# A change to a kernel

A Trainium2 kernel in Tile. Each change is traced through the code before it is run; then its result is given, and at the end why.

## The inputs

From the reference program:

~~~python
D_MODEL = 1024
BATCH = 1
SEQ = 128
DEPTH = 2
DEC_BATCH = 1
DEC_SEQ = 256
PAST_LEN = 128
GRID_W = 64
Q_BLOCK = 128
ROPE_BASE = 10000.0
EPS = 1e-6
A_HEADS = 4
A_KV_HEADS = 2
A_HEAD_DIM = 64
B_HEADS = 4
B_KEY_DIM = 32
B_VAL_DIM = 64
B_GATE_RANK = 16
B_GATE_NORM = 16.0
B_CHUNK = 64
C_HEADS = 4
C_HEAD_DIM = 32
D_HEADS = 4
D_NOPE_DIM = 64
D_ROPE_DIM = 32
D_V_DIM = 64
D_Q_RANK = 192
D_KV_RANK = 128
N_BRANCH = 4
BRANCH_WIDTH = 256
D_FF = 2816
CONV_W = 3
kernel_name = 'hybrid_diffusion_prefix_trunk_step'
~~~

The reference program's inputs, by name, type and shape:

~~~text
x_prompt: float32 [1, 128, 1024]
x_sample: float32 [1, 256, 1024]
c: float32 [1, 1024]
cache_a_k: float32 [1, 2, 128, 2, 64]
cache_a_v: float32 [1, 2, 128, 2, 64]
state_b_fwd: float32 [1, 2, 4, 32, 64]
state_b_bwd: float32 [1, 2, 4, 32, 64]
cache_c_k: float32 [1, 2, 128, 4, 2, 32]
cache_c_v: float32 [1, 2, 128, 4, 64]
cache_d_ckv: float32 [1, 2, 128, 128]
cache_d_krope: float32 [1, 2, 128, 32]
c_ctx: float32 [1024]
w_mod: float32 [2, 1024, 6144]
b_mod: float32 [2, 6144]
norm1_g: float32 [2, 1024]
norm2_g: float32 [2, 1024]
w_in: float32 [2, 1024, 6528]
a_qnorm_g: float32 [2, 64]
a_knorm_g: float32 [2, 64]
b_gate_w_fwd: float32 [2, 16, 128]
b_gate_b_fwd: float32 [2, 128]
b_gate_w_bwd: float32 [2, 16, 128]
b_gate_b_bwd: float32 [2, 128]
b_onorm_g: float32 [2, 64]
c_lq1: float32 [2, 32]
c_lk1: float32 [2, 32]
c_lq2: float32 [2, 32]
c_lk2: float32 [2, 32]
c_onorm_g: float32 [2, 64]
d_qnorm_g: float32 [2, 192]
d_w_uq: float32 [2, 192, 384]
d_kvnorm_g: float32 [2, 128]
d_w_ukv: float32 [2, 128, 512]
w_branch: float32 [2, 4, 256, 1024]
w_out: float32 [2, 1024, 1024]
w_ffu: float32 [2, 1024, 2816]
w_ffg: float32 [2, 1024, 2816]
conv_w: float32 [2, 3, 2816]
conv_b: float32 [2, 2816]
w_ffd: float32 [2, 2816, 1024]
final_g: float32 [1024]
~~~

## The kernel

This version passes the check below. Parts that the changes do not touch are left out, as marked.

~~~python
import math
from collections import deque
import numpy as np
import concourse.bass as bass
from concourse import mybir
from concourse._compat import with_exitstack
F32 = mybir.dt.float32
F32R = mybir.dt.float32r
I32 = mybir.dt.int32
U8 = mybir.dt.uint8
AF = mybir.ActivationFunctionType
ALU = mybir.AluOpType
AX = mybir.AxisListType
PSUM = bass.MemoryType.PSUM
L = 2
NT = 384
EPS = 1e-6
NF = 22
FD = (8, 7, 7)
SEG = ((0, 128), (128, 384))
CS0 = dict(ident=(0, 128), ones=(128, 128), sel=(256, 2), cvec=(258, 16))
NCS0 = 274
CST = dict(trif=(0, 128), trib=(128, 128), bd=(256, 256), cos_a=(512, 128), sin_a=(640, 128), cos_c=(768, 64),
           sin_c=(832, 64), eye2=(896, 32))
NCST = 928
VEC = dict(n1=(0, 8), n2=(8, 8), bmod=(16, 96), cw=(112, 66), cb=(178, 22), fg=(200, 8))
NVEC = 208
GAN = dict(ga=(0, 128), gb=(128, 64), gc=(192, 64), gdq=(256, 192), gdk=(448, 128), lqk=(576, 128), avc=(704, 128))
NGAN = 832
PKD = dict(uq0=(0, 384), uq1=(384, 384), ukv=(768, 512))
PKE = dict(sf=(0, 256), sb=(256, 256), gw=(512, 256))
NPKD, NPKE = 1280, 768
NMSK = 128 + 5 * 32
FK = 3
NU = NT + 2
RC = (0.6127977038364543, -2.043313830363309, 1.8766171890415242)
BACKLOG = 2500.0
class Clock:
    def __init__(self):
        self.t = dict(P=0.0, V=0.0, S=0.0, G=0.0)
        self.ready, self.touch, self.slots = {}, {}, {}
        self.mark = 0.0
# ... lines 43 to 58 left out
    def note(self, eng, fn, args, kw):
        aps = [(k, v) for k, v in list(enumerate(args)) + list(kw.items()) if isinstance(v, bass.AP)]
        if not aps:
            return
# ... lines 63 to 82 left out
    def __init__(self, clk, key, eng):
        self.clk, self.key, self.eng = clk, key, eng
    def __getattr__(self, fn):
        f = getattr(self.eng, fn)
        def go(*args, **kw):
            self.clk.note(self.key, fn, args, kw)
            return f(*args, **kw)
        return go
class Chain:
    def __init__(self, clk):
        self.clk, self.q, self.ready, self.cond = clk, deque(), 0.0, None
    def can(self):
        t = self.clk.t
        return (bool(self.q) and (self.cond is None or self.cond()) and self.ready <= t["P"]
                and max(t["V"], t["S"]) <= t["P"] + BACKLOG)
    def step(self, done):
        name, gen = self.q[0]
        self.clk.mark = 0.0
        try:
            self.cond = next(gen)
        except StopIteration:
            self.cond = None
            done.add(name)
            self.q.popleft()
        self.ready = self.clk.mark
@with_exitstack
def trunk_kernel(es, tc, a, o):
    nc = tc.nc
    clk = Clock()
    V, S, G, PE = (Engine(clk, k, e) for k, e in zip("VSGP", (nc.vector, nc.scalar, nc.gpsimd, nc.tensor)))
    prog, units = [], []
    def plan(us, fn):
        units.extend(us)
        prog.append(fn)
    cp = es.enter_context(tc.tile_pool(name="cp", bufs=1))
    wp = es.enter_context(tc.tile_pool(name="wp", bufs=1))
    ps = es.enter_context(tc.tile_pool(name="ps", bufs=1, space=PSUM))
    wk = es.enter_context(tc.tile_pool(name="wk", bufs=1))
    dp = es.enter_context(tc.tile_pool(name="dp", bufs=1, space=bass.MemoryType.DRAM))
    def T(pool, shape, tag, dt=F32, bufs=1):
        return pool.tile(shape, dt, tag=tag, name=tag, bufs=bufs)
    NB = dict(d=3, m=4, x=1)
    live = {k: [] for k in NB}
    held = set()
    def ptile(tag, hold=False):
        t = ps.tile([128, 512], F32, tag=tag, name=tag, bufs=NB[tag])
        lv = live[tag]
        if len(lv) >= NB[tag]:
            free = [n for n in lv if n not in held] or lv
            old = min(free, key=lambda n: clk.touch.get(n, 0.0))
            lv.remove(old)
            clk.slots[t.name] = clk.touch.get(old, 0.0)
        lv.append(t.name)
        if hold:
            held.add(t.name)
        return t
    def dtile():
        return ptile("d")
    def mtile(hold=False):
        return ptile("m", hold)
    def drop(t):
        held.discard(t.name)
    cs0 = T(cp, [128, NCS0], "cs0")
    cst = T(cp, [128, NCST], "cst")
    msk = T(cp, [128, NMSK], "msk", U8)
    uu = [(T(cp, [128, NU], f"hh{k}", F32R), T(cp, [128, NU], f"hl{k}", F32R)) for k in range(8)]
    hh = [u[:, :NT] for u, _ in uu]
    hl = [u[:, :NT] for _, u in uu]
    hx = [(hh[k], hl[k]) for k in range(8)]
    sums = T(cp, [128, NT], "sums")
    vec = [T(cp, [128, NVEC], f"vec{l}") for l in range(L)]
    modT = [T(cp, [128, 48, 2], f"mod{l}") for l in range(L)]
    cact = T(cp, [128, 8, 32], "cact")
    xd = T(dp, [128, 8 * NT], "xd")
    def view(t, lay, name):
        s, n = lay[name]
        return t[:, s:s + n]
    def C(name):
        return view(cs0, CS0, name) if name in CS0 else view(cst, CST, name)
    def VV(l, name):
        return view(vec[l], VEC, name)
    ident = C("ident")
    xs = [None] * 8
    def xtile(k):
        xs[k] = T(cp, [128, NT], "xs", bufs=8)
        return xs[k]
    RB, HB, AHEAD = 3, 3, 2
    raw, wh, wl = {}, {}, {}
    st = dict(dma=0, conv=0, use=0)
    def issue_dma():
        i = st["dma"]
        src, n = units[i]
        t = T(wp, [128, 1280], "raw", bufs=RB)
        nc.sync.dma_start(t[:, :n], src)
        raw[i] = t
        st["dma"] += 1
    def prefetch():
        while st["dma"] < len(units) and len(raw) < RB:
            issue_dma()
    def issue_conv():
        i = st["conv"]
        n = units[i][1]
        prefetch()
        h = T(wp, [128, 1280], "wh", F32R, bufs=HB)
        lo = T(wp, [128, 1280], "wl", F32R, bufs=HB)
        S.copy(h[:, :n], raw[i][:, :n])
        sub(lo[:, :n], raw[i][:, :n], h[:, :n].bitcast(F32))
        wh[i], wl[i] = h, lo
        raw.pop(i)
        st["conv"] += 1
        prefetch()
    def getw(ahead=AHEAD):
        i = st["use"]
        st["use"] += 1
        while st["conv"] <= min(i + ahead, len(units) - 1):
            issue_conv()
        return wh.pop(i), wl.pop(i)
    def mul(out, x, y):
        V.tensor_tensor(out, x, y, op=ALU.mult)
    def add(out, x, y):
        V.tensor_tensor(out, x, y, op=ALU.add)
    def sub(out, x, y):
        V.tensor_tensor(out, x, y, op=ALU.subtract)
    def mm(out, lhsT, rhs, start, stop):
        PE.matmul(out, lhsT=lhsT, rhs=rhs, start=start, stop=stop)
    def fm(out, w, col, xv, first=True, last=True):
        h, lo = w
        n = len(xv)
        for i, (xh, xl) in enumerate(xv):
            c = slice(col + 128 * i, col + 128 * i + 128)
            mm(out, h[:, c], xh, first and i == 0, False)
            mm(out, lo[:, c], xh, False, False)
            mm(out, h[:, c], xl, False, last and i == n - 1)
            if i % 3 == 2 and i < n - 1:
                yield
    def tmaj(out, w, col, n, k, t, start, stop):
        h, lo = w
        tk = slice(128 * t, 128 * t + 128)
        mm(out, hh[k][:, tk], h[:, col:col + n], start, False)
        mm(out, hl[k][:, tk], h[:, col:col + n], False, False)
        mm(out, hh[k][:, tk], lo[:, col:col + n], False, stop)
    def rsqrt(y, x, t, u):
        def prod(f, c):
            if f is None:
                V.tensor_scalar(u, x, c, None, op0=ALU.mult)
            elif t.free_size() <= 4:
                for i in range(t.free_size()):
                    V.scalar_tensor_tensor(t[:, i], y[:, i], u[:, i], y[:, i], op0=ALU.mult, op1=ALU.mult)
            else:
                mul(t, y, y)
                mul(t, t, u)
        V.tensor_scalar(t.bitcast(I32), x.bitcast(I32), 1, None, op0=ALU.logical_shift_right)
        prod(None, RC[0])
        V.tensor_scalar(y.bitcast(I32), t.bitcast(I32), -1.0, float(0x5F3759DF), op0=ALU.mult, op1=ALU.add)
        prod(y, None)
        V.scalar_tensor_tensor(t, t, RC[1], t, op0=ALU.add, op1=ALU.mult)
        prod(None, -0.5)
        V.scalar_tensor_tensor(y, t, RC[2], y, op0=ALU.add, op1=ALU.mult)
        prod(y, None)
        V.scalar_tensor_tensor(y, t, 1.5, y, op0=ALU.add, op1=ALU.mult)
    cm = {"fin": deque()}
    chains = [Chain(clk), Chain(clk)]
    done = set()
    def pump():
        for c in chains:
            if c.can():
                c.step(done)
    def finish(name):
        while name not in done:
            tgt = next(c for c in chains if any(n == name for n, _ in c.q))
            for c in chains:
                if c is not tgt and c.can():
                    c.step(done)
            assert tgt.cond is None or tgt.cond()
            tgt.step(done)
    def dense(gen):
        for _ in gen:
            pump()
    def split(h, lo, src):
        S.copy(h, src)
        sub(lo, src, h.bitcast(F32))
    def mod_setup():
        cv = C("cvec").rearrange("p (k m) -> p k m", k=8)
        th = T(wk, [128, 8, 2], "th0")
        V.memset(cact, 0.0)
        S.activation(th, cv, AF.Tanh, scale=0.5)
        V.scalar_tensor_tensor(th, th, 1.0, cv, op0=ALU.add, op1=ALU.mult)
        V.tensor_scalar(cact[:, :, 0:2], th, 0.5, None, op0=ALU.mult)
    def mod_fix(l, g, c0, c1):
        d = modT[l][:, 8 * g + c0:8 * g + c1]
        if g in (1, 4):
            n = VV(l, "n1" if g == 1 else "n2")[:, c0:c1].unsqueeze(2).to_broadcast([128, c1 - c0, 2])
            V.scalar_tensor_tensor(d, d, 1.0, n, op0=ALU.add, op1=ALU.mult)
        if g == 2:
            V.tensor_scalar(d, d, 0.5, None, op0=ALU.mult)
    def mod_stream(l, groups, slots):
        box, todo = {}, [(g, k) for g in groups for k in range(8)]
        def load():
            n = len(box.setdefault("q", [])) + box.get("n", 0)
            if n < len(todo):
                g, k = todo[n]
                t = slots(n)
                nc.sync.dma_start(t, a["wmod"][l, 128 * k:128 * k + 128, 1024 * g:1024 * g + 1024])
                box["q"].append(t)
        def pre(depth):
            for _ in range(depth):
                load()
            return iter(())
        def part(g, k):
            if k == 0:
                box["p"] = ptile("x")
            w = box["q"].pop(0)
            box["n"] = box.get("n", 0) + 1
            for c in range(4):
                mm(box["p"][32 * c:32 * c + 32, :256], cact[:, k], w[:, 256 * c:256 * c + 256], k == 0, k == 7)
            load()
            if k == 7:
                box["sb"] = T(wk, [128, 256], "modsb")
                V.tensor_copy(box["sb"], box["p"][:, :256])
            return iter(())
        def turn(g):
            q = ptile("x")
            for i in range(2):
                PE.transpose(q[:, 128 * i:128 * i + 128], box["sb"][:, 128 * i:128 * i + 128], ident)
            src = q[:, :256].rearrange("p (q c m) -> p c q m", q=2, c=4)[:, :, :, 0:2]
            bm = VV(l, "bmod").rearrange("p (g c q m) -> p g c q m", g=6, c=4, q=2)[:, g]
            add(modT[l][:, 8 * g:8 * g + 8].rearrange("p (c q) m -> p c q m", c=4), src, bm)
            mod_fix(l, g, 0, 8)
            return iter(())
        r = [([], lambda: pre(2 if l == 0 else 4))]
        for g in groups:
            for k in range(8):
                r.append(([], lambda g=g, k=k: part(g, k)))
            r.append(([], lambda g=g: turn(g)))
        return r
    def weave(tasks, mods, every=1, skip=0):
        mods = list(mods)
        for i, (us, fn) in enumerate(tasks):
            plan(us, fn)
            if i >= skip and (i - skip) % every == 0 and mods:
                plan(*mods.pop(0))
        for m in mods:
            plan(*m)
    def sumsq(k):
        if k == 0:
            S.activation(sums, xs[k], AF.Square)
        else:
            t = T(wk, [128, 1024], "sq", bufs=2)[:, :NT]
            S.activation(t, xs[k], AF.Square)
            if k < 7:
                cm["fin"].append(lambda: add(sums, sums, t))
            else:
                cm["sq7"] = t
    def small(shape, tag):
        n = math.prod(shape)
        t = T(wk, [128, 24], tag)[:, :n]
        if len(shape) == 3:
            return t.rearrange("p (a b c) -> p a b c", a=shape[0], b=shape[1])
        return t.rearrange("p (a b) -> p a b", a=shape[0])
    def rstd_a():
        p = mtile()
        for t in range(3):
            mm(p[:, 2 * t:2 * t + 2], sums[:, 128 * t:128 * t + 128], C("ones")[:, 0:2], True, True)
        ms = small([3, 1], "rm")
        V.tensor_scalar(ms, p[:, 0:6].rearrange("p (t m) -> p t m", m=2)[:, :, 0:1], 1.0 / 1024, EPS, op0=ALU.mult, op1=ALU.add)
        cm["ms"] = ms
    def rstd_b():
        p, ms = mtile(), cm["ms"]
        for t in range(3):
            mm(p[:, 2 * t:2 * t + 2], cm["sq7"][:, 128 * t:128 * t + 128], C("ones")[:, 0:2], True, True)
        V.scalar_tensor_tensor(ms, p[:, 0:6].rearrange("p (t m) -> p t m", m=2)[:, :, 0:1], 1.0 / 1024, ms, op0=ALU.mult, op1=ALU.add)
        cm["y"] = small([3, 1], "ry")
        rsqrt(cm["y"], ms, small([3, 1], "rt"), small([3, 1], "ru"))
    def rstd_c():
        b = ptile("x")
        for t in range(3):
            mm(b[:, 128 * t:128 * t + 128], cm["y"][:, t].to_broadcast([128, 128]), ident, True, True)
        return b
    def unorm(l, k, gi, si):
        t = T(wk, [128, 1024], "sq", bufs=2)[:, :NU]
        for m, (s, e) in enumerate(SEG):
            V.tensor_scalar(t[:, s:e], xs[k][:, s:e], modT[l][:, 8 * gi + k, m:m + 1], None, op0=ALU.mult)
        V.tensor_copy(t[:, NT:NU], modT[l][:, 8 * si + k])
        uh, ul = uu[k]
        S.copy(uh, t)
        cm["fin"].append(lambda: sub(ul, t, uh.bitcast(F32)))
    def fins():
        while cm["fin"]:
            cm["fin"].popleft()()
    def u_units(l, key):
        def part(u):
            if u == 0:
                cm["up"] = [mtile(), mtile()]
            h, lo = getw(1)
            for kk in range(4):
                k = 4 * u + kk
                uh, ul = uu[k]
                for i in range(2):
                    c = slice(256 * kk + 128 * i, 256 * kk + 128 * i + 128)
                    p = cm["up"][i][:, :NU]
                    mm(p, h[:, c], uh, k == 0, False)
                    mm(p, lo[:, c], uh, False, False)
                    mm(p, h[:, c], ul, False, k == 7)
                if k == 0:
                    rstd_a()
                if k == 2:
                    rstd_b()
                    fins()
                    issue_conv()
                if k == 3:
                    cm["b"] = rstd_c()
                    cm["bs"] = T(wk, [128, NT], "tmpA")
                    S.copy(cm["bs"], cm["b"][:, :NT])
                yield
        return [([(a[key][l, u], 1024)], lambda u=u: part(u)) for u in range(2)]
    def u_evac(i, dst, scale=1.0):
        p = cm["up"][i]
        sh = T(wk, [128, 2], "ush%d" % i)
        V.tensor_scalar(sh, p[:, NT:NU], scale, None, op0=ALU.mult)
        mul(dst, p[:, :NT], cm["bs"])
        for m, (s, e) in enumerate(SEG):
            if m == i:
                V.tensor_scalar(dst[:, s:e], dst[:, s:e], scale, sh[:, m:m + 1], op0=ALU.mult, op1=ALU.add)
            else:
                S.activation(dst[:, s:e], dst[:, s:e], AF.Identity, scale=scale, bias=sh[:, m:m + 1])
    def norm_h(l, k, gi, si, b):
        t = T(wk, [128, 1024], "sq", bufs=2)[:, :NT]
        for m, (s, e) in enumerate(SEG):
            V.scalar_tensor_tensor(t[:, s:e], xs[k][:, s:e], modT[l][:, 8 * gi + k, m:m + 1], b[:, s:e], op0=ALU.mult, op1=ALU.mult)
        for m, (s, e) in enumerate(SEG):
            S.activation(hh[k][:, s:e], t[:, s:e], AF.Identity, bias=modT[l][:, 8 * si + k, m:m + 1])
        for m, (s, e) in enumerate(SEG):
            V.scalar_tensor_tensor(hl[k][:, s:e], t[:, s:e], modT[l][:, 8 * si + k, m:m + 1], hh[k][:, s:e].bitcast(F32),
                                   op0=ALU.add, op1=ALU.subtract)
    def rope(z, h, n, cos, sin, tmp):
        half = n // 4
        for t in range(2):
            zv = z[:, t].rearrange("p h (c s e) -> p h c s e", c=2, s=2)
            tv = tmp[:, t].rearrange("p h (c s e) -> p h c s e", c=2, s=2)
            sv = sin[:, n * t:n * t + n].rearrange("p (c s e) -> p c s e", c=2, s=2)
            for s in range(2):
                mul(tv[:, :, :, s], zv[:, :, :, 1 - s], sv[:, :, s].unsqueeze(1).to_broadcast([128, h, 2, half]))
        mul(z, z, cos.rearrange("p (t n) -> p t n", t=2).unsqueeze(2).to_broadcast([128, 2, h, n]))
        add(z, z, tmp)
    def headnorm(dst, src, n, gains):
        g, h = dst.shape[1:3]
        ms = small([g, h, 1], "rm")
        y = small([g, h, 1], "ry")
        t_ = small([g, h, 1], "rt")
        sq = T(wk, [128, g, h, n], "tmpA")
        S.activation(sq, src, AF.Square)
        V.tensor_reduce(ms, sq, AX.X, ALU.add)
        V.tensor_scalar(ms, ms, 1.0 / n, EPS, op0=ALU.mult, op1=ALU.add)
        rsqrt(y, ms, t_, small([g, h, 1], "ru"))
        mul(dst, src, y.to_broadcast([128, g, h, n]))
        for h0, h1, gain in gains:
            mul(dst[:, :, h0:h1], dst[:, :, h0:h1], gain.unsqueeze(1).unsqueeze(1).to_broadcast([128, g, h1 - h0, n]))
    def pipe(items, stages):
        for s in range(len(items) + len(stages) - 1):
            for j in reversed(range(len(stages))):
                if 0 <= s - j < len(items):
                    stages[j](items[s - j])
            yield
    def E(c):
        return T(mx, [128, NT], "e" + c, bufs=6 if c == "1" else 7)
    def outs(env, j):
        if "o" + j not in env:
            env["o" + j] = (T(mx, [128, 2, NT], "oh", F32R, bufs=2), T(mx, [128, 2, NT], "ol", F32R, bufs=2))
        return env["o" + j]
    def attn(c, prep, qT, kT, v, o2):
        box = {}
        def scores(it):
# ... lines 455 to 465 left out
            else:
# ... lines 467 to 469 left out
                n, e = 1, E(c).unsqueeze(1)
            m1 = T(mx, [128, n], "m1" + c + str(n), bufs=3)
            s1 = T(mx, [128, n], "s1" + c + str(n), bufs=3)
            V.tensor_reduce(m1, pv, AX.X, ALU.max, negate=True)
            for i in range(n):
                S.activation(e[:, i], pv[:, i], AF.Exp, bias=m1[:, i:i + 1], accum_out=s1[:, i:i + 1])
            box[it] = (e, s1)
        def norm(it):
            if it[1] == "p":
                return
            e, s1 = box[it]
            V.reciprocal(s1, s1)
            for i in range(e.shape[1]):
                V.tensor_scalar(e[:, i], e[:, i], s1[:, i:i + 1], None, op0=ALU.mult)
        def tr(it):
            h, t = it
            if t == "p":
                return
            e, _ = box.pop(it)
            f = e.rearrange("p h k -> p (h k)")
            nc_ = f.shape[1] // 128
# ... lines 491 to 496 left out
        def pv_(it):
# ... lines 498 to 502 left out
            out = box["out"]
            pT = box.pop(("T", it))
            if t == 0:
                for i in range(2):
# ... lines 507 to 521 left out
    def tr_evac(dst, srcs, rows=128, scale=None):
        p = mtile()
        for i, s in enumerate(srcs):
            PE.transpose(p[:rows, 128 * i:128 * i + 128], s, ident)
        n = 128 * len(srcs)
        if scale is None:
            S.copy(dst, p[:rows, :n])
        else:
            S.mul(dst, p[:rows, :n], scale)
    def tr_keys(kT, srcs):
        p = mtile()
        for t in range(3):
            PE.transpose(p[:, 128 * t:128 * t + 128], srcs[t], ident)
        S.copy(kT[:, 0:128], p[:, 0:128])
        S.copy(kT[:, 256:512], p[:, 128:384])
    def mixer_a(l, env):
# ... lines 538 to 545 left out
        G.dma_start(o["ak"][l], z[:, 0, 256:384])
        tmp = T(wk, [128, 2, 6, 64], "tmpA")
        rope(qk[:, 1:3], 6, 64, C("cos_a"), C("sin_a"), tmp)
        yield
# ... lines 550 to 555 left out
        def qf(h, t):
            kv, g = h // 2, h % 2
            return qT[64 * kv:64 * kv + 64, g, 128 * t:128 * t + 128]
        def kf(h, s, e):
            kv = h // 2
            return kT[64 * kv:64 * kv + 64, s:e]
        def vf(h, c):
            kv = h // 2
            if c == 1:
                return avc[:, 64 * kv:64 * kv + 64]
            t = 0 if c == 0 else c - 1
            return z[:, t, 384 + 64 * kv:448 + 64 * kv]
        yield from attn("1", None, qf, kf, vf, lambda: outs(env, "A"))
    def mixer_d(l, env):
        z, gan = env["zD"], env["gan"]
# ... lines 571 to 579 left out
        t_ = small([3, 2, 1], "rt")
        junk = T(wk, [128, 192], "tmpA")
        for t in range(3):
            S.activation(junk, z[:, t, 0:192], AF.Square, accum_out=ms[:, t, 0])
# ... lines 584 to 587 left out
        for t in range(3):
            V.scalar_tensor_tensor(z[:, t, 0:192], z[:, t, 0:192], y[:, t, 0], view(gan, GAN, "gdq"), op0=ALU.mult, op1=ALU.mult)
            V.scalar_tensor_tensor(z[:, t, 224:352], z[:, t, 224:352], y[:, t, 1], view(gan, GAN, "gdk"),
                                   op0=ALU.mult, op1=ALU.mult)
        tmp = T(wk, [128, 2, 1, 32], "tmpA")
        rope(z[:, 1:3, 192:224].unsqueeze(2), 1, 32, C("cos_c"), C("sin_c"), tmp)
        gT = env["gT"]
# ... lines 595 to 607 left out
        for t in range(3):
# ... lines 609 to 611 left out
            S.mul(q[:, t], p[:, :384].rearrange("p (h d) -> p h d", h=4), 96 ** -0.5)
            yield lambda: True
        tmp = T(wk, [128, 2, 4, 32], "tmpA")
        rope(q[:, 1:3, :, 64:96], 4, 32, C("cos_c"), C("sin_c"), tmp)
        vv = T(mx, [128, 4, 256], "s4")
# ... lines 617 to 622 left out
        def vf(h, c):
            return vv[:, c, 64 * h:64 * h + 64]
        cur = {}
        def prep(h):
            i = h % 2
            if i == 0:
                cur["k"] = T(mx, [96, 2, 512], "k4")
                cur["q"] = T(mx, [96, 2, NT], "q32")
                kT = cur["k"]
                for s, e, src in ((0, 128, dT1[64:96, 0:128]), (128, 256, krc[64:96]), (256, 512, dT1[64:96, 128:384])):
                    V.tensor_copy(kT[64:96, :, s:e], src.unsqueeze(1).to_broadcast([32, 2, e - s]))
            p = mtile()
            mm(p[0:64, :], ukv[:, 64 * h:64 * h + 64], cT, True, True)
            S.copy(cur["k"][0:64, i], p[0:64, :])
            tr_evac(cur["q"][:, i], [q[:, t, h] for t in range(3)], rows=96)
        def qf(h, t):
            return cur["q"][:, h % 2, 128 * t:128 * t + 128]
        def kf(h, s, e):
            return cur["k"][:, h % 2, s:e]
        yield from attn("2", prep, qf, kf, vf, lambda: outs(env, "D"))
    def out_T(d, env, j):
        for q in range(2):
            p = mtile()
            for t in range(3):
                PE.transpose(p[:, 128 * t:128 * t + 128], d[:, t, 2 * q:2 * q + 2].rearrange("p h d -> p (h d)"), ident)
            oh, ol = outs(env, j)
            split(oh[:, q], ol[:, q], p[:, :NT])
            yield
    def mixer_c(l, env):
# ... lines 652 to 681 left out
        def vf(h, c):
            if c == 1:
                return cvc[:, 64 * h:64 * h + 64]
            t = 0 if c == 0 else c - 1
            return zv[:, t, 64 * h:64 * h + 64]
        oc = T(mx, [128, 3, 4, 64], "oc")
        box = {}
        def dims(t):
            return (128, 0) if t == 0 else (384, 128)
# ... lines 691 to 706 left out
        def norm(it):
            nk, _ = dims(it[1])
            (e0, e1), s1 = box[it]
            V.reciprocal(s1, s1)
            mul(s1[:, 1:2], s1[:, 1:2], nlam)
            V.tensor_scalar(e1[:, :nk], e1[:, :nk], s1[:, 1:2], None, op0=ALU.mult)
            V.scalar_tensor_tensor(e0[:, :nk], e0[:, :nk], s1[:, 0:1], e1[:, :nk], op0=ALU.mult, op1=ALU.add)
        def tr(it):
            nk, _ = dims(it[1])
            e0 = box.pop(it)[0][0]
            p = mtile()
            for c in range(nk // 128):
                PE.transpose(p[:, 128 * c:128 * c + 128], e0[:, 128 * c:128 * c + 128], ident)
            at = E("1")
            S.copy(at[:, :nk], p[:, :nk])
            box["T", it] = at
        def pv_(it):
            h, t = it
            nt = dims(t)[0] // 128
            at = box.pop(("T", it))
            if t == 0:
                box["o"] = mtile(True)
            po = box["o"]
            for c in range(nt):
                mm(po[:, 64 * t:64 * t + 64], at[:, 128 * c:128 * c + 128], vf(h, c + (t > 0)), c == 0, c == nt - 1)
            if t == 2:
                S.copy(oc[:, :, h], po[:, :192].rearrange("p (t d) -> p t d", t=3))
                drop(po)
        yield from pipe([(h, t) for h in range(4) for t in range(3)], [scores, norm, tr, pv_])
        headnorm(oc, oc, 64, ((0, 4, gc),))
        yield lambda: "bA" in done
        yield from out_T(oc, env, "C")
    def mixer_b(l, env):
        gan, qk, gT = env["gan"], env["bqk"], env["gT"]
        pk = T(mx, [128, NPKE], "pk")
        G.dma_start(pk, a["pke"][l])
        yield lambda: "zB" in done
        z = env["zB"]
        gw = view(pk, PKE, "gw")
# ... lines 746 to 752 left out
        S.activation(u, u, AF.Exp, scale=-1.0)
        S.activation(u, u, AF.Ln, bias=1.0)
        V.scalar_tensor_tensor(x, x, 0.0, u, op0=ALU.min, op1=ALU.subtract)
        yield
        bF = T(mx, [128, NT], "dT0")
# ... lines 758 to 765 left out
        srcs = ((0, bF, 127), (0, bB, 0), (1, bF, 127), (2, bB, 0))
        for i, (t, b, last) in enumerate(srcs):
            c = slice(128 * t, 128 * t + 128)
            S.activation(kd[:, i], b[:, c], AF.Exp, scale=-1.0, bias=b[:, 128 * t + last:128 * t + last + 1])
        for i, (t, b, last) in enumerate(srcs):
            mul(kd[:, i], kd[:, i], qk[:, 1, 128 * t:128 * t + 128])
        gl = T(mx, [128, 2], "gl")
# ... lines 773 to 775 left out
        qs = T(mx, [128, 4, 128], "rt2")
        for i, (t, b) in enumerate(((1, bF), (1, bB), (2, bF), (2, bB))):
            S.activation(qs[:, i], b[:, 128 * t:128 * t + 128], AF.Exp)
        for i, t in enumerate((1, 1, 2, 2)):
            mul(qs[:, i], qs[:, i], qk[:, 0, 128 * t:128 * t + 128])
        p = mtile()
# ... lines 782 to 787 left out
        kvp = T(mx, [128, 2, 256], "q32")
        for i, (t, b, last) in enumerate(srcs):
            p = mtile()
            mm(p[:, :256], kdt[:, i], z[:, t, 0:256], True, True)
# ... lines 792 to 803 left out
        box = {}
        def factors(lv):
# ... lines 806 to 815 left out
            rb = b[:, :, 1, 0:1].to_broadcast([128, nb, w])
            sub(e[0][:, :, 1], f[:, :, 1], rf)
            sub(e[0][:, :, 0], b[:, :, 0], rb)
            sub(e[1][:, :, 0], rf, f[:, :, 0])
            sub(e[1][:, :, 1], rb, b[:, :, 1])
            S.activation(ex, ex, AF.Exp)
            mul(ex, ex, qk)
# ... lines 823 to 871 left out
        S.activation(th, rz, AF.Tanh, scale=0.5)
        V.tensor_scalar(th, th, 1.0, 0.5, op0=ALU.add, op1=ALU.mult)
# ... lines 874 to 876 left out
        mul(ob, ob, th)
        yield lambda: "bD" in done
        yield from out_T(ob, env, "B")
    def w_ad(l, env, mods):
        box = {}
        slots = ("pk", "rt2", "s4", "k4", "rt1")
        q = []
        def modload(i):
            tag = slots[i % len(slots)]
            t = T(mx, [128, 1024], tag)
            nc.sync.dma_start(t, a["wmp"][i // 2, i % 2])
            q.append(t)
        def modmm(k):
            p = mtile()
            w = [q.pop(0), q.pop(0)]
            for kk in range(8):
                c = kk % 4
                mm(p[32 * c:32 * c + 32, :256], cact[:, kk], w[kk // 4][:, 256 * c:256 * c + 256], kk < 4, kk >= 4)
            sb = T(wk, [128, 256], "modsb")
            S.copy(sb, p[:, :256])
            box["m", k] = (p, sb)
            for i in range(2):
                if box["i"] < 16:
                    modload(box["i"])
                    box["i"] += 1
        def modsel(k):
            p, sb = box.pop(("m", k))
            for i in range(2):
                mm(p[:, 256 + 2 * i:258 + 2 * i], sb[:, 128 * i:128 * i + 128], C("sel"), True, True)
            for i in range(2):
                add(modT[l][:, 8 * i + k], p[:, 256 + 2 * i:258 + 2 * i], VV(l, "bmod")[:, 2 * (8 * i + k):2 * (8 * i + k) + 2])
                mod_fix(l, i, k, k + 1)
        def start():
            if mods:
                box["i"] = 5
                for i in range(2):
                    modload(i)
                nc.sync.dma_start(vec[0], a["vec"][0])
                for k in range(8):
                    nc.sync.dma_start(xtile(k), a["x"][:, NT * k:NT * k + NT])
                issue_dma()
                for i in range(2, 4):
                    modload(i)
                issue_dma()
                modload(4)
                modmm(0)
                modsel(0)
                for k in range(8):
                    sumsq(k)
                    fins()
                rstd_a()
                rstd_b()
                modmm(1)
                cm["b"] = rstd_c()
                issue_conv()
            box["b"] = cm["b"]
            norm_h(l, 0, 1, 0, box["b"])
            if mods:
                modsel(1)
            yield
        def part(k):
            if k == 0:
                box["a"] = [dtile() for _ in range(3)]
                box["d"] = [mtile() for _ in range(2)]
            if k < 7:
                norm_h(l, k + 1, 1, 0, box["b"])
            if mods and k < 6:
                modmm(k + 2)
            if mods and k in (1, 2, 3, 4):
                if k == 1:
                    nc.sync.dma_start(cst, a["cst"])
                elif k == 2:
                    nc.sync.dma_start(env["gan"], a["gan"][0])
                elif k == 3:
                    box["mf"] = T(wk, [128, NMSK], "tmpA")
                    nc.sync.dma_start(box["mf"], a["msk"])
                    nc.sync.dma_start(vec[1], a["vec"][1])
                else:
                    V.tensor_copy(msk, box["mf"])
            w = getw(1 if l and k < 2 else AHEAD)
            if l and k < 2:
                u_evac(k, env["bqk"][:, k], 1.0 if k else 32 ** -0.5)
            for t in range(3):
                if k == 0 and t == 2:
                    box["d"].append(mtile())
                tmaj(box["a"][t][:, :512], w, 0, 512, k, t, k == 0, k == 7)
                tmaj(box["d"][t][:, :384], w, 512, 384, k, t, k == 0, k == 7)
                yield
            if mods and k < 6:
                modsel(k + 2)
        def evac():
            for t in range(3):
                S.copy(env["zA"][:, t], box["a"][t])
                V.tensor_copy(env["zD"][:, t], box["d"][t][:, :384])
            yield
        plan([], start)
        for k in range(8):
            plan([(a["wad"][l, k], 896)], lambda k=k: part(k))
        plan([], evac)
    def w_tm(env, name, key, l, n, nu):
        box = {}
        per = 8 // nu
        def part(u):
            if u == 0:
                box["p"] = [dtile() for _ in range(3)]
            w = getw()
            for i in range(per):
                k = u * per + i
                for t in range(3):
                    tmaj(box["p"][t][:, :n], w, i * n, n, k, t, k == 0, k == 7)
                    if n > 256:
                        yield
                if n <= 256:
                    yield
            if u == nu - 1:
                for t in range(3):
                    (V.tensor_copy if t == 1 else S.copy)(env[name][:, t], box["p"][t][:, :n])
                done.add(name)
        return [([(a[key][l, u], per * n)], lambda u=u: part(u)) for u in range(nu)]
    def w_bqk(env, l):
        box = {}
        def part(u):
            if u == 0:
                box["p"] = [dtile(), dtile()]
            h, lo = getw()
            for kk in range(4):
                k = 4 * u + kk
                for i in range(2):
                    c = slice(256 * kk + 128 * i, 256 * kk + 128 * i + 128)
                    p = box["p"][i][:, :NT]
                    mm(p, h[:, c], hh[k], k == 0, False)
                    mm(p, lo[:, c], hh[k], False, False)
                    mm(p, h[:, c], hl[k], False, k == 7)
                yield
            if u == 1:
                for i in range(2):
                    S.mul(env["bqk"][:, i], box["p"][i][:, :NT], 1.0 if i else 32 ** -0.5)
        return [([(a["wbqk"][l, u], 1024)], lambda u=u: part(u)) for u in range(2)]
    def branch(l, j, i, env):
        merged = env["m"]
        def part(k):
            if k == 0:
                finish("ABCD"[j] + str(l))
                if i == 3:
                    merged["h"] = [(T(mx, [128, 4, NT], t, F32R), 4) for t in ("zC", "zA")]
                    merged["l"] = [(T(mx, [128, n, NT], t, F32R), n) for t, n in (("zV", 2), ("zD", 3), ("rt2", 3))]
            oh, ol = env["o" + "ABCD"[j]]
            ox = [(oh[:, q], ol[:, q]) for q in range(2)]
            w = getw()
            p = dtile()
            yield from fm(p[:, :NT], w, 0, hx)
            g = T(mx, [128, NT], "gt")
            S.activation(g, p[:, :NT], AF.Tanh, scale=0.5)
            yield
            p = dtile()
            yield from fm(p[:, :NT], w, 1024, ox)
            t = T(cp, [128, NT], "xs", bufs=8) if i == 0 else T(mx, [128, NT], "gp")
            V.scalar_tensor_tensor(t, g, 1.0, p[:, :NT], op0=ALU.add, op1=ALU.mult)
            if i == 0:
                merged["f"][k] = t
            elif i < 3:
                add(merged["f"][k], merged["f"][k], t)
            else:
                add(t, merged["f"][k], t)
                nc.sync.dma_start(xtile(k), a["x"][:, NT * k:NT * k + NT] if l == 0 else xd[:, NT * k:NT * k + NT])
                two = []
                for part_ in ("h", "l"):
                    q = k
                    for tl, n in merged[part_]:
                        if q < n:
                            two.append(tl[:, q])
                            break
                        q -= n
                split(two[0], two[1], t)
                merged["x"].append(tuple(two))
            if k == 7:
                done.add("b" + "ABCD"[j])
            yield
        return [([(a["wgb"][l, 8 * i + k], 1280)], lambda k=k: part(k)) for k in range(8)]
    def resid(l, g, d, p):
        for m, (s, e) in enumerate(SEG):
            V.scalar_tensor_tensor(xs[d][:, s:e], p[:, s:e], modT[l][:, 8 * g + d, m:m + 1], xs[d][:, s:e], op0=ALU.mult, op1=ALU.add)
        sumsq(d)
    def w_out(l, env):
        def part(d):
            w = getw()
            fins()
            p = dtile()
            yield from fm(p[:, :NT], w, 0, env["m"]["x"])
            resid(l, 2, d, p)
            unorm(l, d, 4, 3)
            yield
        return [([(a["wo"][l, d], 1024)], lambda d=d: part(d)) for d in range(8)]
    def conv(l, f, p):
        cw = VV(l, "cw").rearrange("p (w f) -> p w f", w=3)
        c = T(fp, [128, NT], "fc", bufs=4)
        S.activation(c, p, AF.Identity, scale=cw[:, 1, f:f + 1], bias=VV(l, "cb")[:, f:f + 1])
        for s, e in SEG:
            V.scalar_tensor_tensor(c[:, s + 1:e], p[:, s:e - 1], cw[:, 0, f:f + 1], c[:, s + 1:e], op0=ALU.mult, op1=ALU.add)
            V.scalar_tensor_tensor(c[:, s:e - 1], p[:, s + 1:e], cw[:, 2, f:f + 1], c[:, s:e - 1], op0=ALU.mult, op1=ALU.add)
        S.activation(c, c, AF.Gelu_apprx_tanh)
        return c
    def glu(env, f, c, p):
        mul(c, c, p)
        split(env["ah"][:, f], env["al"][:, f], c)
    def ffn_first(l, env):
        box = {}
        def start():
            norm_h(l, 0, 4, 3, cm["b"])
            box["p"] = [dtile(), dtile(), dtile(), mtile(), mtile()]
            yield
        def part(k):
            if k < 7:
                norm_h(l, k + 1, 4, 3, cm["b"])
            w = getw(1 if k < 2 else AHEAD)
            h, lo = w
            if k < 2:
                box[k] = T(fp, [128, NT], "pu", bufs=2)
                u_evac(k, box[k])
            for i in range(2 * FK):
                if k == 0 and i == 5:
                    box["p"].append(mtile())
                c = slice(128 * i, 128 * i + 128)
                p = box["p"][i][:, :NT]
                mm(p, h[:, c], hh[k], k == 0, False)
                mm(p, lo[:, c], hh[k], False, False)
                mm(p, h[:, c], hl[k], False, k == 7)
            yield
            if k == 2:
                box["c"] = conv(l, 0, box[0])
            if k == 3:
                glu(env, 0, box["c"], box[1])
            if k == 7:
                env["late"] = deque(lambda f=f: late(f) for f in range(FK))
                env["late"].popleft()()
        def late(f):
            c = conv(l, 1 + f, box["p"][2 * f][:, :NT])
            glu(env, 1 + f, c, box["p"][2 * f + 1][:, :NT])
        return [([], start)] + [([(a["wf0"][l, k], 256 * FK)], lambda k=k: part(k)) for k in range(8)]
    def ffn_up(l, env):
        box = {}
        def up(f):
            w = getw()
            p = mtile() if f == FK + 1 else dtile()
            yield from fm(p[:, :NT], w, 0, hx)
            if env["late"]:
                env["late"].popleft()()
            box["c"] = conv(l, f, p[:, :NT])
            yield
        def gate(f):
            w = getw()
            p = dtile()
            yield from fm(p[:, :NT], w, 0, hx)
            if env["late"]:
                env["late"].popleft()()
            glu(env, f, box["c"], p[:, :NT])
            yield
        r = []
        for f in range(FK + 1, NF):
            for i, fn in enumerate((up, gate)):
                r.append(([(a["wf"][l, 2 * (f - FK - 1) + i], 1024)], lambda fn=fn, f=f: fn(f)))
        return r
    def ffn_down(l, env):
        def part(d, i):
            f0 = sum(FD[:i])
            if i == 0:
                env["p"] = dtile()
            w = getw()
            fins()
            xv = [(env["ah"][:, f], env["al"][:, f]) for f in range(f0, f0 + FD[i])]
            yield from fm(env["p"][:, :NT], w, 0, xv, i == 0, i == len(FD) - 1)
            if i == len(FD) - 1:
                resid(l, 5, d, env["p"])
                if l + 1 < L:
                    G.dma_start(xd[:, NT * d:NT * d + NT], xs[d])
                    unorm(l + 1, d, 1, 0)
            yield
        return [([(a["wfd%d" % i][l, d], 128 * FD[i])], lambda d=d, i=i: part(d, i)) for d in range(8) for i in range(len(FD))]
    mx = fp = None
    def opener(env, l):
        def fn():
            nonlocal mx
            cm["mx"] = tc.tile_pool(name="mx", bufs=1)
            mx = cm["mx"].__enter__()
            done.clear()
            env["gan"] = T(mx, [128, NGAN], "gan")
            if l:
                G.dma_start(env["gan"], a["gan"][l])
            env["zA"] = T(mx, [128, 3, 512], "zA")
            env["zD"] = T(mx, [128, 3, 384], "zD")
            env["zC"] = T(mx, [128, 3, 512], "zC")
            env["zV"] = T(mx, [128, 3, 256], "zV")
            env["bqk"] = T(mx, [128, 2, NT], "bqk")
            env["gT"] = T(mx, [33, NT], "gT")
            return iter(())
        return fn
    def begin(env, l):
        def fn():
            chains[0].q.extend([("A" + str(l), mixer_a(l, env)), ("C" + str(l), mixer_c(l, env))])
            chains[1].q.extend([("D" + str(l), mixer_d(l, env)), ("B" + str(l), mixer_b(l, env))])
            return iter(())
        return fn
    def zb(env, l):
        def fn():
            finish("A" + str(l))
            env["zB"] = T(mx, [128, 3, 512], "zA")
            return iter(())
        return fn
    def closer(env):
        def fn():
            nonlocal fp
            cm["mx"].__exit__(None, None, None)
            cm["fp"] = tc.tile_pool(name="fp", bufs=1)
            fp = cm["fp"].__enter__()
            env["ah"] = T(fp, [128, NF, NT], "act_h", F32R)
            env["al"] = T(fp, [128, NF, NT], "act_l", F32R)
            return iter(())
        return fn
    def fclose():
        cm["fp"].__exit__(None, None, None)
        return iter(())
    for l in range(L):
# ... lines 1199 to 1204 left out
        plan([], begin(env, l))
        mods = mod_stream(0, (2, 3, 4, 5), lambda n: T(wk, [128, 1024], "sq", bufs=2)) if l == 0 else []
        weave(w_tm(env, "zC", "wcqk", l, 512, 4) + w_tm(env, "zV", "wcv", l, 256, 2) + ([] if l else w_bqk(env, l)), mods[:9])
        plan([], zb(env, l))
        weave(w_tm(env, "zB", "wbvr", l, 512, 4), mods[9:13])
        weave(branch(l, 0, 0, env) + branch(l, 3, 1, env) + branch(l, 2, 2, env) + branch(l, 1, 3, env), mods[13:])
        weave(w_out(l, env) + u_units(l, "wu"), [])
        plan([], closer(env))
        mods = mod_stream(1, range(6), lambda n: T(fp, [128, 1024], "mraw", bufs=4)) if l == 0 else []
        if mods:
            plan(*mods.pop(0))
        weave(ffn_first(l, env) + ffn_up(l, env) + ffn_down(l, env), mods, 1, 10)
    nc.sync.dma_start(cs0, a["cs0"])
    mod_setup()
    for fn in prog:
        dense(fn())
    assert st["use"] == len(units)
    fclose()
    rstd_a()
    rstd_b()
    b = rstd_c()
    yp = es.enter_context(tc.tile_pool(name="yp", bufs=8))
    for k in range(8):
        y = T(yp, [128, NT], "y", bufs=8)
        V.scalar_tensor_tensor(y, xs[k], VV(0, "fg")[:, k:k + 1], b[:, :NT], op0=ALU.mult, op1=ALU.mult)
        (nc.sync if k % 2 else nc.scalar).dma_start(o["y"][:, NT * k:NT * k + NT], y)
_OUTS = dict(y=(128, 8 * NT), ak=(L, 128, 128), av=(L, 128, 128), bf=(L, 128, 64), bb=(L, 128, 64), ck=(L, 128, 256),
             cv=(L, 128, 256), ckv=(L, 128, 128), kr=(L, 128, 32))
def _constants():
    f = np.float32
    c, c0 = np.zeros((128, NCST), f), np.zeros((128, NCS0), f)
    def put(name, v):
        s, n = (CS0 if name in CS0 else CST)[name]
        (c0 if name in CS0 else c)[:, s:s + n] = v
# ... lines 1239 to 1248 left out
    for nm, d in (("a", 64), ("c", 32)):
        half = d // 4
        inv = (f(10000.0) ** (-np.arange(half, dtype=f) / f(half))).astype(f)
        co, si = np.zeros((256, d), f), np.zeros((256, d), f)
        for r in range(2):
            ang = (pos[r][:, None] * inv[None, :]).astype(f)
            for s in range(2):
                q = slice(r * 2 * half + s * half, r * 2 * half + (s + 1) * half)
                co[:, q] = np.cos(ang)
                si[:, q] = np.sin(ang) * (1 if s else -1)
        put("cos_" + nm, co.reshape(2, 128, d).transpose(1, 0, 2).reshape(128, 2 * d))
        put("sin_" + nm, si.reshape(2, 128, d).transpose(1, 0, 2).reshape(128, 2 * d))
    m = np.zeros((128, NMSK), f)
    def xor_mask(w, n):
        s, t = i[:, None], i[None, :n]
        return (s // (2 * w) == t // (2 * w)) & (s // w != t // w)
    m[:, 0:128] = xor_mask(32, 128)
    for lv in range(5):
        m[:, 128 + 32 * lv:160 + 32 * lv] = np.tile(xor_mask(16 >> lv, 32)[:32], (4, 1))
    return c0, c, m
def _pack(x):
# ... lines 1270 to 1276 left out
    def fmv(v):
        return v.reshape(L, -1, 128).transpose(0, 2, 1)
    def put(t, lay, name, v, r0=0, r1=128):
        s, n = lay[name]
        t[:, r0:r1, s:s + n] = v
# ... lines 1282 to 1289 left out
    def bc(v):
        return v[:, None, :]
# ... lines 1292 to 1334 left out
    def ktile(v, per):
        n = v.shape[2]
        return v.reshape(L, 8 // per, per, 128, n).transpose(0, 1, 3, 2, 4).reshape(L, 8 // per, 128, per * n)
# ... lines 1338 to 1341 left out
    def ctile(v, kt):
        return v.reshape(L, kt, 128, -1, 128).transpose(0, 3, 2, 1, 4)
# ... lines 1344 to 1354 left out
    f0 = 0
    for i, n in enumerate(FD):
        d["wfd%d" % i] = fd[:, :, :, f0:f0 + n].reshape(L, 8, 128, 128 * n)
        f0 += n
# ... lines 1359 to 1362 left out
def kernel(**inputs):
# ... lines 1364 to 1369 left out
    a = {k: nc.dram_tensor(k + "_in", v.shape, mybir.dt.from_np(v.dtype), kind="ExternalInput").ap() for k, v in arrays.items()}
    o = {k: nc.dram_tensor(k + "_out", s, F32, kind="ExternalOutput").ap() for k, s in _OUTS.items()}
# ... lines 1372 to 1383 left out
~~~

## The check

Each version is built for the chip and then run in the instruction-level simulator with its race detector on. The run must end, and the outputs must be finite and agree with the reference within bounds. A version can fail by a data race, a semaphore race, a deadlock, NaN or inf, wrong values, a read of memory that it has not written, or a refusal by the build. The simulator fills memory that was never written with NaN and refuses most reads of bytes that still belong to an earlier tile. Tile gives a tile its slot at its first write; tiles of one tag take their slots in the order in which the code first writes them, while other ready work may be reordered; a deadlock over slots is found when the kernel is built. The race detector takes semaphore waits and drains, with what follows from them, as order. Queue order serves between TensorE's matmuls and transposes, except in the row-tile case below; on another engine it does not order a compute instruction's write after an earlier compute instruction's read, whatever the distance. It also counts as data races, when nothing orders them, two engines on one PSUM bank and 32-partition quadrant, reads included; two matmuls from different row tiles of one tiling mode into one bank and quadrant; and two Pool instructions in which different Q7 cores both read or both write the same 16 partitions, the cores being counted from each operand's start partition. A wait on an engine's compute instruction covers its earlier compute instructions. Most reads of SBUF or PSUM bytes last written under another tensor's name are refused, padding included.

## Change 1, to the kernel above

~~~diff
--- before.py
+++ after.py
@@ -167,7 +167,7 @@
         xs[k] = T(cp, [128, NT], "xs", bufs=8)
         return xs[k]
     RB, HB, AHEAD = 3, 3, 2
-    raw, wh, wl = {}, {}, {}
+    raw, wh, wl, pend = {}, {}, {}, deque()
     st = dict(dma=0, conv=0, use=0)
     def issue_dma():
         i = st["dma"]
@@ -186,16 +186,24 @@
         h = T(wp, [128, 1280], "wh", F32R, bufs=HB)
         lo = T(wp, [128, 1280], "wl", F32R, bufs=HB)
         S.copy(h[:, :n], raw[i][:, :n])
-        sub(lo[:, :n], raw[i][:, :n], h[:, :n].bitcast(F32))
         wh[i], wl[i] = h, lo
-        raw.pop(i)
         st["conv"] += 1
-        prefetch()
+        pend.append(i)
+    def flush():
+        while pend:
+            i = pend.popleft()
+            n = units[i][1]
+            sub(wl[i][:, :n], raw[i][:, :n], wh[i][:, :n].bitcast(F32))
+            raw.pop(i)
+            prefetch()
     def getw(ahead=AHEAD):
         i = st["use"]
         st["use"] += 1
+        flush()
         while st["conv"] <= min(i + ahead, len(units) - 1):
             issue_conv()
+        if i in pend:
+            flush()
         return wh.pop(i), wl.pop(i)
     def mul(out, x, y):
         V.tensor_tensor(out, x, y, op=ALU.mult)
@@ -257,6 +265,7 @@
             tgt.step(done)
     def dense(gen):
         for _ in gen:
+            flush()
             pump()
     def split(h, lo, src):
         S.copy(h, src)
@@ -405,15 +414,20 @@
                 V.tensor_scalar(dst[:, s:e], dst[:, s:e], scale, sh[:, m:m + 1], op0=ALU.mult, op1=ALU.add)
             else:
                 S.activation(dst[:, s:e], dst[:, s:e], AF.Identity, scale=scale, bias=sh[:, m:m + 1])
-    def norm_h(l, k, gi, si, b):
-        t = T(wk, [128, 1024], "sq", bufs=2)[:, :NT]
-        for m, (s, e) in enumerate(SEG):
-            V.scalar_tensor_tensor(t[:, s:e], xs[k][:, s:e], modT[l][:, 8 * gi + k, m:m + 1], b[:, s:e], op0=ALU.mult, op1=ALU.mult)
-        for m, (s, e) in enumerate(SEG):
-            S.activation(hh[k][:, s:e], t[:, s:e], AF.Identity, bias=modT[l][:, 8 * si + k, m:m + 1])
-        for m, (s, e) in enumerate(SEG):
-            V.scalar_tensor_tensor(hl[k][:, s:e], t[:, s:e], modT[l][:, 8 * si + k, m:m + 1], hh[k][:, s:e].bitcast(F32),
-                                   op0=ALU.add, op1=ALU.subtract)
+    def norm_h(l, k, gi, si, b, lag=1):
+        def lo(k, t):
+            for m, (s, e) in enumerate(SEG):
+                V.scalar_tensor_tensor(hl[k][:, s:e], t[:, s:e], modT[l][:, 8 * si + k, m:m + 1], hh[k][:, s:e].bitcast(F32),
+                                       op0=ALU.add, op1=ALU.subtract)
+        if k < 8:
+            t = T(wk, [128, 1024], "sq", bufs=2)[:, :NT]
+            for m, (s, e) in enumerate(SEG):
+                V.scalar_tensor_tensor(t[:, s:e], xs[k][:, s:e], modT[l][:, 8 * gi + k, m:m + 1], b[:, s:e], op0=ALU.mult, op1=ALU.mult)
+            for m, (s, e) in enumerate(SEG):
+                S.activation(hh[k][:, s:e], t[:, s:e], AF.Identity, bias=modT[l][:, 8 * si + k, m:m + 1])
+            cm["fin"].append(lambda: lo(k, t))
+        while len(cm["fin"]) > (lag if k < 7 else 0):
+            cm["fin"].popleft()()
     def rope(z, h, n, cos, sin, tmp):
         half = n // 4
         for t in range(2):
@@ -933,13 +947,14 @@
             norm_h(l, 0, 1, 0, box["b"])
             if mods:
                 modsel(1)
+            norm_h(l, 1, 1, 0, box["b"])
             yield
         def part(k):
             if k == 0:
                 box["a"] = [dtile() for _ in range(3)]
                 box["d"] = [mtile() for _ in range(2)]
-            if k < 7:
-                norm_h(l, k + 1, 1, 0, box["b"])
+            if k < 6:
+                norm_h(l, k + 2, 1, 0, box["b"])
             if mods and k < 6:
                 modmm(k + 2)
             if mods and k in (1, 2, 3, 4):
@@ -1059,8 +1074,8 @@
         sumsq(d)
     def w_out(l, env):
         def part(d):
+            fins()
             w = getw()
-            fins()
             p = dtile()
             yield from fm(p[:, :NT], w, 0, env["m"]["x"])
             resid(l, 2, d, p)
@@ -1083,11 +1098,12 @@
         box = {}
         def start():
             norm_h(l, 0, 4, 3, cm["b"])
+            norm_h(l, 1, 4, 3, cm["b"])
             box["p"] = [dtile(), dtile(), dtile(), mtile(), mtile()]
             yield
         def part(k):
-            if k < 7:
-                norm_h(l, k + 1, 4, 3, cm["b"])
+            if k < 6:
+                norm_h(l, k + 2, 4, 3, cm["b"])
             w = getw(1 if k < 2 else AHEAD)
             h, lo = w
             if k < 2:
@@ -1102,9 +1118,9 @@
                 mm(p, lo[:, c], hh[k], False, False)
                 mm(p, h[:, c], hl[k], False, k == 7)
             yield
-            if k == 2:
+            if k == 5:
                 box["c"] = conv(l, 0, box[0])
-            if k == 3:
+            if k == 6:
                 glu(env, 0, box["c"], box[1])
             if k == 7:
                 env["late"] = deque(lambda f=f: late(f) for f in range(FK))
@@ -1141,8 +1157,8 @@
             f0 = sum(FD[:i])
             if i == 0:
                 env["p"] = dtile()
+            fins()
             w = getw()
-            fins()
             xv = [(env["ah"][:, f], env["al"][:, f]) for f in range(f0, f0 + FD[i])]
             yield from fm(env["p"][:, :NT], w, 0, xv, i == 0, i == len(FD) - 1)
             if i == len(FD) - 1:
~~~

### Trace

1. Hunks in order.
   - `pend` is added as a deque.
   - `issue_conv` keeps the `wh` copy, defers the `wl` subtract and `raw.pop`, and drops its trailing `prefetch()`.
   - `flush` does the deferred work. It is called at the head of `getw`, again when `i in pend`, and at every `dense` yield. Tags `raw`, `wh` and `wl` have 3 slots each.
   - `norm_h` gains `lag` and queues its low part on `cm["fin"]` (tag `sq`, 2 slots; `hl[k]`).
   - `w_ad.start` adds `norm_h(l, 1, ...)`, and `part(k)` calls `norm_h(k + 2)` for k < 6.
   - `w_out` and `ffn_down` move `fins()` ahead of `getw()`.
   - `ffn_first` gets the same two-ahead `norm_h`. Its `conv` moves from k==2 to k==5 and its `glu` from k==3 to k==6.

2. Weight ring: can `raw[i]` be missing? In layer 0's `start`, two `issue_dma()` calls give raw 0 and 1. `issue_conv()` then prefetches raw 2, copies unit 0 and leaves pend=[0]. The yield flushes: `sub` for unit 0, pop 0, prefetch raw 3. `part(0)` calls `getw(2)`, which issues units 1 and 2 while raw holds {1,2,3}, so pend=[1,2]. In a middle trip pend grows by one and the next yield empties it. After the two `getw(1)` calls in the FFN, k==2 issues two. Pend never reaches 3 with another conversion due, so the key always exists. At the end `min(i + ahead, len(units) - 1)` stops the loop.

3. Can a matmul read `wl` before its subtract is emitted? Unit i is either flushed earlier or still in `pend` at its own `getw`, and `if i in pend: flush()` handles the latter before `wl.pop(i)`. Because `flush` looks up `wl[i]`, an earlier pop would break it, but the same line rules that out. `wl` first writes remain in index order. The slot of unit i-3 is asked for only once i-2 is the unit in use, so all reads of the old tile are already in the code. In `u_units(l, "wu")`, `issue_conv()` at k==2 takes the slot of the last `w_out` unit, which is finished. The raw slot is refilled by a DMA emitted after `raw.pop(i)`, hence after both reads. No slot cycle arises here.

4. `sq` slots with the lag. `norm_h(0)` leaves fin=[lo0]. `norm_h(1)` takes the second slot, and the queue of 2 exceeds lag 1, so lo0 is emitted. `norm_h(2)` then takes lo0's slot, which has no readers left, and lo1 follows. In the last trip `norm_h(7)` reuses the slot of tile 5 (lo5 is out), and lag 0 drains lo6 and lo7. `hl[k]` is therefore emitted before `part(k)`: hl[0] in `start`, hl[1] in part 0, hl[6] and hl[7] in part 5. The lambda captures `k` and `t` of its own call, so late binding does no harm. Operands are the same tiles on the Vector engine as before.

5. Who writes the modulation that the earlier `norm_h` calls read? The high part reads `modT[l][:, 8 * gi + k, m:m + 1]` with gi=1, and the Activation instruction reads `modT[l][:, 8 * si + k, m:m + 1]` with si=0. For layer 0, groups 0 and 1 are written only by `modsel(k)`: `add(modT[l][:, 8 * i + k], ...)` followed by `mod_fix`. `mod_stream(0, (2, 3, 4, 5), ...)` covers the other groups.
   - In `start`: `modmm(0)`, `modsel(0)`, `modmm(1)`, then `norm_h(0)` reads columns 8 and 0, which are written. `modsel(1)` follows, and the added `norm_h(1)` reads columns 9 and 1, also written.
   - In `part(0)`: the first call is now `norm_h(l, 2, 1, 0, ...)`, which reads `modT[0][:, 10, m]` and `modT[0][:, 2, m]`. `modmm(k + 2)`, i.e. `modmm(2)`, comes after it, and `modsel(2)` stands at the end of `part(0)`, after the `tmaj` loop.

   The old code called `norm_h(k + 1)` here, whose columns `modsel(k+1)` had filled one part earlier.

6. Could something else cover columns 10 and 2? `modT` comes from `cp` with one slot per tag and no memset. `modsel(0)` writes columns 0 and 8, and `modsel(1)` columns 1 and 9. The call of `w_ad` is in left-out lines. Still, `start` under `if mods:` is the printed place that loads `vec[0]` and `x` and first runs `sumsq`, so layer 0 must take it. Since the read precedes the write in the code, Tile records a later write after this read and cannot turn the order around. The middle trip is the same: part 3 reads column 13 before `modsel(5)`. The last is part 5, which reads column 15 before `modsel(7)`. Columns 10 to 15 are all read unwritten, on every schedule.

7. Does anything excuse those bytes? `V.scalar_tensor_tensor(t[:, s:e], xs[k]..., modT..., b...)` multiplies by the pointer scalar, so it reads those bytes. No earlier tile's data lies under that name to be read as finite values.

8. Layer 1: `mod_stream(1, range(6), ...)` fills all of `modT[1]` during the layer-0 FFN, so two-ahead is sound there. For `ffn_first` in layer 0, groups 3 and 4 come from the stream woven with the branches and exhausted by `weave` before `w_out`. Both cases hold.

9. `fins()` before `getw()`: `getw` touches neither `sq` nor `uu`. The pending adds and subtracts are only emitted sooner, still before the next `sumsq` asks for a slot.

10. `ffn_first` with conv at k==5: `box[0]` and `box[1]` are two `pu` slots filled at k=0 and 1, with no third `pu`. `conv` at 5 writes one `fc` tile out of four slots, `glu` at 6 consumes it, and `late` starts at 7. Its order holds.

11. Weighing. The ring, the lag and the FFN moves survive the trace. The layer-0 `w_ad` hunk does not: `norm_h(2)` in `part(0)` reads columns 10 and 2 of `mod0` before any instruction writes them. It is certain and comes near the start of the run. The report might be labelled as NaN, but the root is a read of memory never written. The forecast is a failure of that kind.

Verdict before the run: it reads memory that it has not written, or goes out of bounds (chance of passing: 3 in 100).

### Result

The version read memory that it had not written, or went out of bounds.

~~~text
RuntimeError: Attempt to read data for sbuf tensor mod0_93 (id: 28) accessed memory that's uninitialized
~~~

## Trying a fix

Steps 5 and 6 found this fault: `mod0_93` is `modT[0]`, whose columns 10 and 2 `norm_h(l, 2, 1, 0, ...)` reads in `part(0)` before `modsel(2)`. A repair has to place each layer-0 `norm_h(k + 2)` behind `modsel(k + 2)`; its lag still emits `lo(k + 1)` before `part(k + 1)`.

~~~diff
--- before.py
+++ after.py
@@ -954,5 +954,5 @@
                 box["a"] = [dtile() for _ in range(3)]
                 box["d"] = [mtile() for _ in range(2)]
-            if k < 6:
+            if k < 6 and not mods:
                 norm_h(l, k + 2, 1, 0, box["b"])
             if mods and k < 6:
@@ -980,4 +980,5 @@
             if mods and k < 6:
                 modsel(k + 2)
+                norm_h(l, k + 2, 1, 0, box["b"])
         def evac():
             for t in range(3):
~~~

With `mods`, `modsel(k + 2)` now writes both columns before `norm_h(k + 2)` reads them, and part 5 ends by draining `lo6` and `lo7`. The two `sq` slots suffice, since `lo(k)` is emitted before tile k + 2 takes its slot. PSUM tiles keep their order and number. The remaining risk is a second fault in the deferred weight subtracts or the moved FFN work, which the early stop hid; the trace of both looks sound. Chance of passing: 88 in 100.

The patched version passed the check.

The run confirms that layer 0's `part` no longer reads `mod0_93` unwritten and that the rest of change 1 passes with it; the patched version was not run on a chip. The patch cures the fault. It gives up the head-of-part place of `norm_h(l, k + 2, ...)` in layer 0, where the call now follows the `tmaj` loop. The high part of tile k + 2 again comes directly after `modsel(k + 2)` in the code, as it did before change 1, so of the `norm_h` hunks layer 0's `part` keeps only the lagged low part. The two-ahead call stays in layer 1 and in `ffn_first`. Moving `modmm` and `modsel` one trip earlier would be another place to mend; it was not tried. No hunk was tested alone.

## Why change 1 failed

The deciding rule comes from the check: a version can fail by a read of memory that it has not written, and the order of calls in the code decides what has been written. Before the change, `norm_h(l, k + 1, ...)` in `part(k)` followed the `modsel(k + 1)` at the end of the previous part, or in `start` for k = 0.

A chip would be harmed too: by the code, the scale and shift would be whatever those bytes held, and `hh` would be computed from them (not run).

The trace in hindsight. Step 5 decided it, by setting the columns read in `part(0)` against those that `modsel` had filled. Recounted: `norm_h(2)` reads 8 + 2 = 10 and 2, `part(3)` reads 13 before `modsel(5)`, and `part(5)` reads 15 before `modsel(7)`. All three hold.

Step 6 rested partly on the left-out call of `w_ad`. The name `mod0_93` alone does not settle that layer 0 takes this path with `mods` true, since without `mods` those columns would also be unwritten. The patched version changes the order of calls only where `mods` is true, and it passed, which settles it.

The patched version keeps the `pend` ring, the lagged low part, the FFN moves and the added `norm_h(l, 1, ...)` in `start`. This supports the closings of steps 2 to 4 and 8 to 10 in the simulator. The trace named no second fault, and none showed.

To carry over. When a change moves a call one trip earlier in a software pipeline, check every operand it reads, per-column scales and biases included, against the trip in which each is written, and do so separately for each mode of the loop, as with `mods` here.
